# A change to a kernel

A Trainium2 kernel in Tile. Each change is traced through the code before it is run; then its result is given, and at the end why.

## The inputs

From the reference program:

~~~python
D_MODEL = 1024
BATCH = 1
SEQ = 1024
DEPTH = 1
HEAD_DIM = 64
D_MIX = D_MODEL
A_WIDTH = D_MIX // 4
A_HEADS = A_WIDTH // HEAD_DIM
B_WIDTH = D_MIX // 2
B_HEADS = B_WIDTH // HEAD_DIM
B_KV_HEADS = B_HEADS // 4
B_GROUP = B_HEADS // B_KV_HEADS
WINDOW = 128
C_WIDTH = D_MIX // 4
C_HEADS = C_WIDTH // HEAD_DIM
CHUNK = 64
D_FF = (11 * D_MODEL) // 4
CONV_WIDTH = 3
PLE_DIM = 256
ROPE_THETA = 10000.0
EPS = 1e-6
PART_SIZES = [A_WIDTH, A_WIDTH, A_WIDTH, A_WIDTH,
              B_WIDTH, B_KV_HEADS * HEAD_DIM, B_KV_HEADS * HEAD_DIM,
              C_WIDTH, C_WIDTH, C_WIDTH, C_WIDTH]
D_IN = int(sum(PART_SIZES))
SPLITS = [int(v) for v in np.cumsum(PART_SIZES)[:-1]]
kernel_name = "hybrid_hgrn2_swa_retention_trunk"
_drawn_inputs = setup_inputs
def setup_inputs(seed: int = 0) -> dict:
    key = jax.random.key(seed)
    ks = jax.random.split(key, 20)
    nrm = lambda k, shape, scale: jax.random.normal(k, shape, jnp.float32) * scale
    x = nrm(ks[0], (BATCH, SEQ, D_MODEL), 1.0)
    p = nrm(ks[1], (DEPTH, BATCH, SEQ, PLE_DIM), 1.0)
    offset = jax.random.randint(ks[2], (BATCH, 1), 0, 4096, dtype=jnp.int32)
    positions = (offset + jnp.arange(SEQ, dtype=jnp.int32)[None, :]).astype(jnp.int32)
    return {
        "x": x,
        "p": p,
        "positions": positions,
        "attn_norm": 1.0 + nrm(ks[3], (DEPTH, D_MODEL), 0.02),
        "w_in": nrm(ks[4], (DEPTH, D_MODEL, D_IN), D_MODEL ** -0.5),
        "hgrn_lb": nrm(ks[5], (DEPTH, A_WIDTH), 0.5),
        "hgrn_gnorm": 1.0 + nrm(ks[6], (DEPTH, A_WIDTH), 0.02),
        "attn_sinks": nrm(ks[7], (DEPTH, B_HEADS), 1.0),
        "w_out": nrm(ks[8], (DEPTH, D_MIX, D_MODEL), 0.5 * D_MIX ** -0.5),
        "ffn_norm": 1.0 + nrm(ks[9], (DEPTH, D_MODEL), 0.02),
        "w_gate": nrm(ks[10], (DEPTH, D_MODEL, D_FF), D_MODEL ** -0.5),
        "w_up": nrm(ks[11], (DEPTH, D_MODEL, D_FF), D_MODEL ** -0.5),
        "conv_w": nrm(ks[12], (DEPTH, CONV_WIDTH, D_FF), CONV_WIDTH ** -0.5),
        "conv_b": nrm(ks[13], (DEPTH, D_FF), 0.02),
        "w_down": nrm(ks[14], (DEPTH, D_FF, D_MODEL), 0.5 * D_FF ** -0.5),
        "ple_norm": 1.0 + nrm(ks[15], (DEPTH, D_MODEL), 0.02),
        "w_ple_gate": nrm(ks[16], (DEPTH, D_MODEL, D_MODEL), D_MODEL ** -0.5),
        "w_ple_proj": nrm(ks[17], (DEPTH, PLE_DIM, D_MODEL), 0.5 * PLE_DIM ** -0.5),
        "final_norm": 1.0 + nrm(ks[18], (D_MODEL,), 0.02),
    }
def setup_inputs(seed=0):
    import zlib
    import numpy as np
    out = dict(_drawn_inputs(seed))
    spreads = {}
    factors = {'attn_norm': 6.364,
     'hgrn_gnorm': 8.0,
     'attn_sinks': 200.0,
     'ffn_norm': 6.621,
     'conv_b': 21.901,
     'ple_norm': 200.0,
     'final_norm': 24.334,
     'p': 3.026,
     'w_ple_gate': 4.531,
     'w_ple_proj': 3.029}
    for name, (base, spread) in spreads.items():
        noise = np.random.default_rng([zlib.crc32(name.encode()), seed]).standard_normal(out[name].shape)
        drawn = base * np.exp(spread * noise) if base else spread * noise
        out[name] = __import__('jax').numpy.asarray(drawn.astype(out[name].dtype))
    for name, factor in factors.items():
        out[name] = (out[name] * factor).astype(out[name].dtype)
    return out
~~~

## The kernel

This version passes the check below. Parts that the changes do not touch are left out, as marked.

~~~python
import functools
from contextlib import ExitStack
import numpy as np
import concourse.bass as bass
import concourse.tile as tile
from concourse import mybir
from concourse._compat import with_exitstack
F32 = mybir.dt.float32
F32R = mybir.dt.float32r
I32 = mybir.dt.int32
U8 = mybir.dt.uint8
AF = mybir.ActivationFunctionType
ALU = mybir.AluOpType
AX = mybir.AxisListType
PSUM = bass.MemoryType.PSUM
P = 128
T = 1024
D = 1024
KD = D // P
NC = T // P
NF = 22
EPS = 1e-6
H2 = 512
LEVELS = (1, 2, 4, 8, 16, 32, 64)
PIECES = ((0, 512), (512, 768), (768, 1024))
NJ = NF // 2
DOWN = (1, 2, 6, 5, 7, 3, 4)
FT = ["af0", "aq0", "ai0", "af1", "aq1", "ai1", "ag0", "ck0", "cq0", "cv0", "ag1", "ck1", "cq1", "cv1",
      "bk", "bv", "bq0", "bq1", "bq2", "bq3", "cg0", "cg1"]
NS = 3
LATE = ("bq1", "bq2", "bq3", "cg0", "cg1")
C_G1, C_G2, C_G3, C_G4 = 0, 8, 16, 24
C_CW, C_CB, C_GN, C_LB = 32, 32 + 66, 32 + 88, 32 + 90
N_SM = 32 + 92
TWO_PI = 2.0 * np.pi
def _parts():
    parts, rest = [], TWO_PI
    for _ in range(3):
        m, e = np.frexp(rest)
        p = np.ldexp(np.round(m * 256.0), int(e) - 8)
        parts.append(float(p))
        rest -= p
    parts.append(float(np.float32(rest)))
    return parts
PI_PARTS = _parts()
MAGIC = float(1.5 * 2**23)
PI_IN = float(np.nextafter(np.float32(np.pi), np.float32(0)))
DBG = []
@with_exitstack
def trunk(ctx: ExitStack, tc: tile.TileContext, a, out, dbg):
    nc = tc.nc
    V, S, G, TE = nc.vector, nc.scalar, nc.gpsimd, nc.tensor
    cp = ctx.enter_context(tc.tile_pool(name="const", bufs=1))
    big = ctx.enter_context(tc.tile_pool(name="big", bufs=16))
    wp = ctx.enter_context(tc.tile_pool(name="wp", bufs=2))
    ps = ctx.enter_context(tc.tile_pool(name="ps", bufs=1, space=PSUM))
    def dump(name, t):
        if name in dbg:
            nc.sync.dma_start(dbg[name], t.bitcast(F32) if t.dtype == F32R else t)
    def pg(name):
        return ps.tile([P, H2], F32, tag="g", bufs=3, name=name)
    def b1(name):
        return ps.tile([P, H2], F32, tag="b1", bufs=5, name=name)
    def half(h):
        return slice(h * H2, (h + 1) * H2)
    def chunk(c):
        return slice(c * P, (c + 1) * P)
    def split_w(raw, shape, name, e=V):
        hi = wp.tile(shape, F32R, tag="whi", bufs=2, name=f"wh_{name}")
        S.copy(hi, raw)
        lo = wp.tile(shape, F32R, tag="wlo", bufs=2, name=f"wl_{name}")
        e.tensor_tensor(out=lo, in0=raw, in1=hi.bitcast(F32), op=ALU.subtract)
        return hi, lo
    def load_w(src, nk, name, n=P, e=V):
        with tc.high_priority(offset=3000):
            raw = wp.tile([P, nk, n], F32, tag="wraw", bufs=1, name=f"wr_{name}")
            nc.sync.dma_start(raw, src)
            return split_w(raw, [P, nk, n], name, e)
    def mm3(o, wh, wl, xh, xl, first, last, on=False):
        TE.matmul(o, wh, xh, start=first, stop=False, skip_group_check=on)
        TE.matmul(o, wh, xl, start=False, stop=False, skip_group_check=on)
        TE.matmul(o, wl, xh, start=False, stop=last, skip_group_check=on)
    ident = cp.tile([P, P], F32, name="ident")
    small = cp.tile([P, N_SM], F32, name="small")
    ones = cp.tile([P, 2], F32, name="ones")
    rs1 = cp.tile([P, T], F32, tag="rs", bufs=1, name="rs1")
    G.memset(ones, 1.0)
    def col(i):
        return small[:, i:i + 1]
    def rsqrt(y, v, n, pool):
        h = pool.tile([P, n], F32, tag="rq_h", bufs=2, name="rq_h")
        t = pool.tile([P, n], F32, tag="rq_t", bufs=2, name="rq_t")
        V.tensor_scalar(out=t.bitcast(I32), in0=v.bitcast(I32), scalar1=1, scalar2=None,
                        op0=ALU.logical_shift_right)
        V.tensor_scalar(out=y.bitcast(I32), in0=t.bitcast(I32), scalar1=-1.0, scalar2=float(0x5F3759DF),
                        op0=ALU.mult, op1=ALU.add)
        V.tensor_scalar(out=h, in0=v, scalar1=-0.5, scalar2=None, op0=ALU.mult)
        for _ in range(3):
            V.tensor_tensor(out=t, in0=y, in1=y, op=ALU.mult)
            V.tensor_tensor(out=t, in0=t, in1=h, op=ALU.mult)
            V.scalar_tensor_tensor(out=y, in0=t, scalar=1.5, in1=y, op0=ALU.add, op1=ALU.mult)
    def rms_sum(acc, cols, name, rest=None):
# ... lines 103 to 109 left out
        v = cp.tile([P, 8], F32, tag="rb_v", bufs=2, name=f"rb_v{name}")
        y = cp.tile([P, 8], F32, tag="rb_y", bufs=2, name=f"rb_y{name}")
# ... lines 112 to 114 left out
    def rms_spread(y, name):
        pb = b1(f"rb_{name}")
        n = y.shape[-1]
        for c in range(n):
            TE.matmul(pb[:, chunk(c)], y[:, c:c + 1].to_broadcast([P, P]), ident, start=True, stop=True)
        return pb[:, :n * P]
    def rms_bc(acc, rs, cols, name, rest=None):
        y = rms_sum(acc, cols, name, rest)
        n = y.shape[-1]
        for c0 in range(0, n, 4):
            m = min(4, n - c0)
            pb = rms_spread(y[:, c0:c0 + m], name)
            if rs is None:
                return pb
            S.copy(rs[:, cols.start + c0 * P:cols.start + (c0 + m) * P], pb)
    att = tc.tile_pool(name="att", bufs=1)
    ap = att.__enter__()
    lmask = ap.tile([P, 8, P], U8, name="lmask")
    rmask = ap.tile([P, 4, P], F32, name="rmask")
    qdec = ap.tile([P, 2, P], F32, name="qdec")
    kdec = ap.tile([P, 4], F32, name="kdec")
    wmask = ap.tile([P, P], F32, name="wmask")
    tmask = ap.tile([P, P], F32, name="tmask")
    rope = ap.tile([P, 2], F32, name="rope")
    sink = ap.tile([P, 8], F32, name="sink")
    nsink = ap.tile([P, 8], F32, name="nsink")
    xh, xl = [], []
    acc = ap.tile([P, T], F32, tag="zq", bufs=2, name="acc1")
    first = [[(pg if n * 2 + h < 3 else b1)(f"z_{FT[n]}{h}") for h in range(2)] for n in range(NS)]
    S.copy(ones[:, 1:2], ones[:, 0:1])
    idle = ap.tile([P, H2], F32, tag="st", bufs=2, name="idle")
# ... lines 146 to 150 left out
    with tc.high_priority(offset=100000):
        xs = [ap.tile([P, T], F32, tag="zg", bufs=4, name=f"x{k}") for k in range(4)]
        xs += [ap.tile([P, T], F32, tag=t, bufs=1, name=f"x{4 + k}") for k, t in enumerate(("ob", "zo"))]
        both = ap.tile([P, 2, T], F32, tag="ob2", bufs=1, name="x67")
        xs += [both[:, k, :] for k in range(2)]
        for k in range(KD):
            x = xs[k]
            hi = big.tile([P, T], F32R, tag="big", name=f"xh{k}")
            lo = big.tile([P, T], F32R, tag="big", name=f"xl{k}")
            if k % 2 == 0:
                raw = ap.tile([P, 2, NS * P], F32, tag=("s0", "s1", "kt", "zt")[k // 2], bufs=1, name=f"wr_s{k}")
# ... lines 162 to 172 left out
            else:
                sq = ap.tile([P, T], F32, tag="zv", bufs=2, name=f"sq{k}")
# ... lines 175 to 186 left out
    lm32 = ap.tile([P, 8, P], I32, tag="zF", bufs=1, name="lm32")
# ... lines 188 to 191 left out
    def project(name, post):
        wh, wl = load_w(a["w_in"][FT.index(name) - NS], KD, name, e=G if name in LATE else V)
        os = [pg(f"z_{name}{h}") for h in range(2)]
        steps = [(h, k) for h in range(2) for k in range(KD)]
        if name == FT[-1]:
            steps = [(h, k) for k in range(KD) for h in range(2)]
        for n, (h, k) in enumerate(steps):
            mm3(os[h], wh[:, k, :], wl[:, k, :], xh[k][:, half(h)], xl[k][:, half(h)], k == 0, k == KD - 1)
            if n % 4 == 3 and n < 2 * KD - 1:
                yield 2.6
        post(os)
        yield 2.6
# ... lines 204 to 206 left out
        def some():
            nonlocal owed
            while owed > 0:
                g = next(fill, None)
                if g is None:
                    break
                owed -= g
# ... lines 214 to 219 left out
    def scaled(dst, o):
        for h in range(2):
            V.tensor_tensor(out=dst[:, half(h)], in0=o[h], in1=rs1[:, half(h)], op=ALU.mult)
    def zt(name, tag, bufs):
        return ap.tile([P, T], F32, tag=tag, bufs=bufs, name=name)
    def plain(o, name, tag, bufs):
        t = zt(name, tag, bufs)
        scaled(t, o)
        return t
    def transposed(src, name, evac):
        for h in range(2):
            pt = b1(f"{name}{h}")
            for c in range(4):
                TE.transpose(pt[:, chunk(c)], src[:, chunk(h * 4 + c)], ident)
            evac(h, pt.rearrange("p (c d) -> p c d", c=4))
    def token_major(src, name, tag, bufs):
        t = ap.tile([P, NC, P], F32, tag=tag, bufs=bufs, name=name)
        transposed(src, "t" + name, lambda h, pt: S.copy(t[:, h * 4:h * 4 + 4, :], pt))
        return t
    def gate(o, name):
        g = plain(o, name, "zg", 4)
        for h in range(2):
            S.activation(o[h], g[:, half(h)], AF.Sigmoid)
            V.tensor_tensor(out=g[:, half(h)], in0=o[h], in1=g[:, half(h)], op=ALU.mult)
        return g
    def head_out(po, dst):
        pv = po.rearrange("p (c d) -> p c d", c=NC)
        sq = ap.tile([P, NC, 64], F32, tag="kt", bufs=1, name="hsq")
        S.square(sq, pv)
        v = ap.tile([P, NC], F32, tag="hv", bufs=2, name="hv")
        y = ap.tile([P, NC], F32, tag="hy", bufs=2, name="hy")
        V.tensor_reduce(out=v, in_=sq, axis=AX.X, op=ALU.add)
        V.tensor_scalar(out=v, in0=v, scalar1=1.0 / 64, scalar2=EPS, op0=ALU.mult, op1=ALU.add)
        rsqrt(y, v, NC, ap)
        V.tensor_tensor(out=dst.rearrange("p c (e d) -> p (c e) d", e=2), in0=pv,
                        in1=y[:, :, None].to_broadcast([P, NC, 64]), op=ALU.mult)
    def states(kt, vt, decay, name):
        st = ap.tile([P, NC, 2, 64], F32, tag="st", bufs=2, name=f"st{name}")
# ... lines 258 to 276 left out
        steps = states(kt, vt, decay, name)
# ... lines 278 to 290 left out
    def split(src, gain, name, e=V, parts=1):
        hi, lo = [big.tile([P, T], F32R, tag="big", name=x + name) for x in "hl"]
        for i in range(parts):
            c = slice(i * T // parts, (i + 1) * T // parts)
            if gain is None:
                S.copy(hi[:, c], src[:, c])
                e.tensor_tensor(out=lo[:, c], in0=src[:, c], in1=hi[:, c].bitcast(F32), op=ALU.subtract)
            else:
                S.mul(hi[:, c], src[:, c], gain)
                V.scalar_tensor_tensor(out=lo[:, c], in0=src[:, c], scalar=gain, in1=hi[:, c].bitcast(F32),
                                       op0=ALU.mult, op1=ALU.subtract)
        return hi, lo
    def gated(zo, g, gain, name):
        def evac(h, pt):
            gv = g[:, half(h)].rearrange("p (c d) -> p c d", c=4)
            if gain is None:
                V.tensor_tensor(out=gv, in0=pt, in1=gv, op=ALU.mult)
            else:
                V.scalar_tensor_tensor(out=gv, in0=pt, scalar=gain, in1=gv, op0=ALU.mult, op1=ALU.mult)
        transposed(zo.rearrange("p c d -> p (c d)"), "g" + name, evac)
        dump("mix" + name, g)
        return g
    lbt = ap.tile([P, 2], F32, name="lbt")
    oml = ap.tile([P, 2], F32, name="oml")
# ... lines 315 to 320 left out
    def hgrn_f(j, of):
        f = zt(f"f{j}", "zf", 1)
        k = zt(f"k{j}", "zk", 2)
        scaled(f, of)
        S.activation(k, f, AF.Sigmoid, scale=-1.0)
        S.activation(f, f, AF.Sigmoid)
        V.tensor_scalar(out=k, in0=k, scalar1=oml[:, j:j + 1], scalar2=None, op0=ALU.mult)
        V.tensor_scalar(out=f, in0=f, scalar1=oml[:, j:j + 1], scalar2=lbt[:, j:j + 1], op0=ALU.mult, op1=ALU.add)
        return f, k
    def hgrn_q(j, o):
        q = ap.tile([P, 2, 2, H2], F32, tag=("qs", "ob2")[j], bufs=1, name=f"q{j}")
        for hd in range(2):
            r = slice(hd * 64, hd * 64 + 64)
            G.memset(q[r, :, 1 - hd, :], 0.0)
        for h in range(2):
            for hd in range(2):
                r = slice(hd * 64, hd * 64 + 64)
                V.tensor_tensor(out=q[r, h, hd, :], in0=o[h][r], in1=rs1[r, half(h)], op=ALU.mult)
        return q
# ... lines 340 to 342 left out
        def odd(n, x):
            return x.rearrange("p e (b two m) -> p e b two m", two=2, m=LEVELS[n])[:, :, :, 1, :]
        def diagonal(h):
            for hd in range(2):
                r = slice(hd * 64, hd * 64 + 64)
                pt = b1(f"l{j}d{h}{hd}")
                for c in range(4):
                    tk = chunk(h * 4 + c)
                    TE.matmul(pt[:, chunk(c)], k[r, tk], q[r, h, hd, chunk(c)], start=True, stop=True)
                V.tensor_tensor(out=sT[hd][:, half(h)].rearrange("p (c t) -> p c t", c=4),
                                in0=pt.rearrange("p (c t) -> p c t", c=4),
                                in1=ident[:, None, :].to_broadcast([P, 4, P]), op=ALU.mult)
# ... lines 355 to 399 left out
    cosT = ap.tile([P, T], F32, name="cosT")
    sinT = ap.tile([P, T], F32, name="sinT")
# ... lines 402 to 424 left out
    def beside(work, side):
        side = iter(side)
        for t in work:
            yield t
            next(side, None)
        for _ in side:
            pass
    def roped(o, name, tag, bufs):
        z = zt(name, tag, bufs)
        t = zt("t" + name, "ob" if name in ("ck0", "cq0") else "zf", 1)
        for h in range(2):
            for i in range(4):
                j = i ^ 1
                S.copy(t[32 * j:32 * j + 32, half(h)], o[h][32 * i:32 * i + 32])
            V.tensor_tensor(out=z[:, half(h)], in0=o[h], in1=cosT[:, half(h)], op=ALU.mult)
        (G if name in LATE else V).tensor_tensor(out=t, in0=t, in1=sinT, op=ALU.mult)
        V.tensor_tensor(out=z, in0=z, in1=t, op=ALU.add)
        return z
    def retention(j, zo, k, q, v):
        sT = [zt(f"sc{j}{hd}", f"s{hd}", 1) for hd in range(2)]
        kt = ap.tile([P, NC, P], F32, tag="kt", bufs=1, name=f"kc{j}")
        def evac(h, pt):
            V.tensor_tensor(out=kt[:, h * 4:h * 4 + 4, :].rearrange("p c (e d) -> p c e d", e=2),
                            in0=pt.rearrange("p c (e d) -> p c e d", e=2),
                            in1=kdec[:, None, 2 * j:2 * j + 2, None].to_broadcast([P, 4, 2, 64]), op=ALU.mult)
# ... lines 450 to 467 left out
    def window(k, vt, heads):
        ks2, kl2 = k
        vd = ap.tile([P, NC, P], F32, tag="kt", bufs=1, name="vd")
        V.tensor_tensor(out=vd[:, :NC - 1, :], in0=vt[:, :NC - 1, :], in1=vt[:, 1:, :], op=ALU.subtract)
        todo = [(i, hd, n0) for i in range(4) for hd in range(2) for n0 in range(0, NC, 2)]
        live = {}
        def first(i, hd, n0):
            if hd == 0 and n0 == 0:
                live[i] = heads(i)
            if n0 == 0:
                live[i, hd] = [ap.tile([P, NC], F32, tag=t, bufs=2, name=f"{t}{i}{hd}") for t in ("bmx", "bden")]
# ... lines 479 to 484 left out
            pr = ap.tile([P, 2, P], F32, tag="pr", bufs=2, name=f"pr{i}{hd}{n0}")
# ... lines 486 to 503 left out
        def second(i, hd, n0, pr):
            tp = b1(f"tb{i}{hd}{n0}")
            pT = ap.tile([P, 2, 2, P], F32, tag="pT", bufs=3, name=f"pT{i}{hd}{n0}")
            for u in range(2):
                TE.transpose(tp[:, chunk(u)], pr[:, u, :], ident)
            tv = tp[:, :2 * P].rearrange("p (u t) -> p u t", u=2)
            S.copy(pT[:, 1, :, :], tv)
            V.tensor_tensor(out=pT[:, 0, :, :], in0=tv, in1=tmask[:, None, :].to_broadcast([P, 2, P]), op=ALU.mult)
            return pT
        def third(i, hd, n0, pT):
# ... lines 514 to 523 left out
            if n0 == NC - 2:
                mx, den = live[i, hd]
                hh = i + 4 * hd
                es = ap.tile([P, NC], F32, tag="bes", bufs=2, name=f"es{i}{hd}")
# ... lines 528 to 542 left out
    def window_out(i, zo):
        hi = big.tile([P, T], F32R, tag="big", name=f"hmb{i}")
        lo = big.tile([P, T], F32R, tag="big", name=f"lmb{i}")
        def evac(h, pt):
            pt = pt.rearrange("p c d -> p (c d)")
            S.copy(hi[:, half(h)], pt)
            V.tensor_tensor(out=lo[:, half(h)], in0=pt, in1=hi[:, half(h)].bitcast(F32), op=ALU.subtract)
        transposed(zo.rearrange("p c d -> p (c d)"), f"mb{i}", evac)
        dump(f"mixb{i}", hi)
        return hi, lo
    with tc.high_priority(offset=100000):
        rms_bc(acc, rs1, slice(0, T), "x")
    got = {}
    def keep(name, fn):
        def post(o):
            got[name] = fn(o)
        return project(name, post)
    def tiles_of(*gens):
        for g in gens:
            yield from g
    def value(n, tag="zt", bufs=1):
        return keep(n, lambda o: plain(o, n, tag, bufs))
    def rot(n, tag):
        return keep(n, lambda o: roped(o, n, tag, 2))
    def gates(n):
        return keep(n, lambda o: gate(o, n))
    def out_tile(n, tag="zo"):
        return ap.tile([P, NC, P], F32, tag=tag, bufs=1, name=n)
    def gain(j):
        return small[:, C_GN + j:C_GN + j + 1]
    mix = {}
    def mix_tile(name, z, gate, gain):
        mix[name] = gated(z, got[gate], gain, name)
        yield 0.9
# ... lines 577 to 589 left out
    zc = [out_tile(f"oc{j}", ("zo", "zF")[j]) for j in range(2)]
    mixed_in(retention(0, zc[0], got["ck0"], got["cq0"], got["cv0"]),
             tiles_of(rot("ck1", "zk"), mix_tile("a1", z, "ag1", gain(1)), rot("cq1", "zq"), value("cv1")), 1, 5.0)
    mixed_in(retention(1, zc[1], got["ck1"], got["cq1"], got["cv1"]),
             tiles_of(rot("bk", "zk"), value("bv"), rot("bq0", "zq")), 1)
    vb = token_major(got["bv"], "vb", "zv", 2)
    kl2 = [ap.tile([P, T], F32R, tag="st", bufs=2, name=f"kl{hd}") for hd in range(2)]
    ks2 = [ap.tile([P, T], F32R, tag=f"s{hd}", bufs=1, name=f"kh{hd}") for hd in range(2)]
    for hd in range(2):
        r = slice(hd * 64, hd * 64 + 64)
        for x in (0, 64):
            S.copy(ks2[hd][x:x + 64], got["bk"][r])
        for x in (0, 64):
            V.tensor_tensor(out=kl2[hd][x:x + 64], in0=got["bk"][r], in1=ks2[hd][r].bitcast(F32), op=ALU.subtract)
    zb = [None] * 4
    def heads(i):
        q = []
        qs = ap.tile([P, 2, T], F32R, tag="qs", bufs=1, name=f"qs{i}")
        for hd in range(2):
            r = slice(hd * 64, hd * 64 + 64)
            o = slice(64 - hd * 64, P - hd * 64)
            t = qs[:, hd, :]
            S.copy(t[r], got[f"bq{i}"][r])
            V.tensor_tensor(out=t[o], in0=got[f"bq{i}"][r], in1=t[r].bitcast(F32), op=ALU.subtract)
            q.append(t)
        if i == 1:
            both = ap.tile([P, 2, NC, P], F32, tag="ob2", bufs=1, name="ob12")
            zb[1:3] = [both[:, x, :, :] for x in range(2)]
        elif i != 2:
            zb[i] = ap.tile([P, NC, P], F32, tag="zt" if i else "ob", bufs=1, name=f"ob{i}")
# ... lines 620 to 623 left out
    mh += [window_out(i, zb[i]) for i in range(4)]
    mh += [split(gated(zc[j], got[f"cg{j}"], None, f"c{j}"), None, f"c{j}") for j in range(2)]
    att.__exit__(None, None, None)
    fp = ctx.enter_context(tc.tile_pool(name="ffn", bufs=1))
    dp = ctx.enter_context(tc.tile_pool(name="spill", bufs=1, space=bass.MemoryType.DRAM))
    BUFS = {"hx": 6, "r": 8, "gs": 1, "cv": 1, "us": 2, "w4": 1, "w5": 1, "ws": 3}
    def f4(tag, name, shape=(P, T), dt=F32):
        if tag == "big":
            return big.tile(list(shape), dt, tag="big", name=name)
        if tag in ("wraw", "whi", "wlo"):
            return wp.tile(list(shape), dt, tag=tag, bufs=1 if tag == "wraw" else 2, name=name)
        return fp.tile(list(shape), dt, tag=tag, bufs=BUFS[tag], name=name)
    def two(tile_):
        return tile_.rearrange("p (a t) -> p a t", a=2)
    def hl(hi, lo, src, e=V):
        S.copy(hi, src)
        e.tensor_tensor(out=lo, in0=src, in1=hi.bitcast(F32), op=ALU.subtract)
    def sum_squares(acc, src, first, cols=slice(0, T), tag="us", e=G):
        if first:
            S.square(acc[:, cols], src[:, cols])
        else:
            sq = f4(tag, "sq2")
            S.square(sq[:, cols], src[:, cols])
            e.tensor_tensor(out=acc[:, cols], in0=acc[:, cols], in1=sq[:, cols], op=ALU.add)
    r_dram = [dp.tile([P, T], F32, name=f"rd{d}") for d in range(KD)]
    pp_dram = [dp.tile([KD, P, H2], F32, name=f"ppd{h}") for h in range(2)]
    he_dram = [dp.tile([P, H2], F32, name=f"hed{j}") for j in range(NJ)]
    ho_dram = [dp.tile([P, T], F32, name=f"hod{j}") for j in range(NJ)]
    ta_dram = [dp.tile([P, T], F32, name=f"tad{j}") for j in range(NJ)]
    tb_dram = [dp.tile([P, T], F32, name=f"tbd{j}") for j in range(NJ)]
    s_dram = [dp.tile([4, P, H2], F32, name=f"sd{j}") for j in range(NJ)]
    B = {n: [None] * 4 for n in range(1, 8)}
    acc2 = f4("ws", "acc2")
    r = [f4("r", f"r{d}") for d in range(KD)]
    pT = []
    wpp = []
    def load_raw(src, name, n):
        with tc.high_priority(offset=3000):
            raw = f4("wraw" if n < 3 else ("w4", "w5", "wraw")[n % 3], f"wr_{name}", (P, KD, P))
            nc.sync.dma_start(raw, src)
            return split_w(raw, [P, KD, P], name)
    def out_tile_half(d, h):
        wh, wl = load_raw(a["w_out"][d], f"wo{d}{h}", 8 * h + d)
        c = half(h)
        nc.sync.dma_start(r[d][:, c], a["xT"][d][:, c])
        o = pg(f"o{d}{h}")
        for k in range(KD):
            mm3(o, wh[:, k, :], wl[:, k, :], mh[k][0][:, c], mh[k][1][:, c], k == 0, k == KD - 1)
        V.tensor_tensor(out=r[d][:, c], in0=o, in1=r[d][:, c], op=ALU.add)
        G.dma_start(r_dram[d][:, c], r[d][:, c])
        sum_squares(acc2, r[d], d == 0, c, tag="ws", e=G if d < KD - 2 else V)
    def norm(d, h, rs):
        c = half(h)
        V.scalar_tensor_tensor(out=r[d][:, c], in0=r[d][:, c], scalar=col(C_G2 + d), in1=rs, op0=ALU.mult, op1=ALU.mult)
    def first_halves(rs):
        for j in range(4):
            t = f4("hx", f"b1{j}", (P, 2, 2, H2), F32R)
            for i in range(2):
                norm(j + 4 * i, 0, rs)
                hl(t[:, 0, i, :], t[:, 1, i, :], r[j + 4 * i][:, half(0)])
                B[1 + i][j] = (t[:, 0, i, :], t[:, 1, i, :])
    def load_p():
        for h in range(2):
            raw = f4(("gs", "cv")[h], f"p{h}", (P, 2, H2))
            nc.sync.dma_start(raw, a["pT"][:, :, half(h)])
            t = f4("hx", f"pT{h}", (P, 2, 2, H2), F32R)
            hl(t[:, 0], t[:, 1], raw)
            pT.append(t)
    for d in range(KD):
# ... lines 693 to 703 left out
    for n, (h, i, d) in enumerate((h, i, d) for h in range(2) for i in range(2) for d in range(4)):
        hi, lo = wpp[i]
# ... lines 706 to 708 left out
        if d % 2 == 0:
            st = f4(("gs", "cv", "us")[n // 2 % 3], f"pst{n}", (P, 2, H2))
        S.copy(st[:, d % 2, :], o)
        if d % 2:
# ... lines 713 to 719 left out
    def form(n, j, src, tag):
        t = f4(tag, f"b{n}{j}", (P, 2, H2), F32R)
        hl(t[:, 0], t[:, 1], src)
        B[n][j] = (t[:, 0], t[:, 1])
    def minus(out, x, y):
        V.tensor_tensor(out=out, in0=x, in1=y, op=ALU.subtract)
    def weights_up_1(f):
        g = f4("ws" if f == 2 else "w5" if f > 2 and f % 2 else "wraw", f"wg{f}")
        nc.sync.dma_start(g.rearrange("p (k c) -> p k c", k=KD), a["w_gu"][f, 0])
        hi, lo = [f4(t, f"{t}g{f}", dt=F32R) for t in ("whi", "wlo")]
        hl(hi, lo, g)
        return g, {n + 1: (hi[:, half(n)], lo[:, half(n)]) for n in range(2)}
# ... lines 732 to 734 left out
        def put(src, ns, hi, lo):
            hl(hi, lo, src)
            for i, n in enumerate(ns):
                A[n] = (hi[:, half(i)], lo[:, half(i)])
# ... lines 739 to 748 left out
    class Unit:
        def __init__(self, f, A):
            self.f, self.A = f, A
            self.bank = {}
        def prod(self, n):
            to = {2: "a", 5: "d", 3: "d"}.get(n, "b")
            first = to not in self.bank
            if first:
                self.bank[to] = (pg if to == "a" else b1)(f"g{to}{self.f}")
            wh, wl = [x.rearrange("p (k c) -> p k c", k=4) for x in self.A[n]]
            for k in range(4):
                xh, xl = B[n][k]
                mm3(self.bank[to], wh[:, k, :], wl[:, k, :], xh, xl, first and k == 0, k == 3, not first)
        def early(self):
            self.prod(1)
            self.prod(2)
        def rest(self):
            f, bank = self.f, self.bank
            gs, cv, us = [f4(t, f"{t}{f}") for t in ("gs", "cv", "us")]
            g0, g1 = [gs[:, half(i)] for i in range(2)]
            u0, u1 = [us[:, half(i)] for i in range(2)]
            def w(j):
                return col(C_CW + 3 * f + j)
            def copy(out, to):
                S.copy(out, bank[to])
            def plus(out, to):
                V.tensor_tensor(out=out, in0=bank[to], in1=out, op=ALU.add)
            def conv():
                S.activation(cv, gs, AF.Identity, bias=col(C_CB + f), scale=w(2))
                V.scalar_tensor_tensor(out=cv[:, 1:], in0=gs[:, :T - 1], scalar=w(1), in1=cv[:, 1:],
                                       op0=ALU.mult, op1=ALU.add)
                V.scalar_tensor_tensor(out=cv[:, 2:], in0=gs[:, :T - 2], scalar=w(0), in1=cv[:, 2:],
                                       op0=ALU.mult, op1=ALU.add)
                S.activation(cv, cv, AF.Gelu_apprx_tanh)
# ... lines 783 to 785 left out
            if f == 0:
                self.prod(5)
                copy(u1, "d")
                self.prod(3)
                copy(g1, "d")
# ... lines 791 to 793 left out
                self.prod(7)
                plus(u1, "b")
            else:
                if f > 2:
                    s1 = fp.tile([P, H2], F32, tag="s1", bufs=1, name=f"s1{f}")
                    self.prod(1)
                    copy(s1, "b")
                    self.prod(5)
                    copy(u1, "d")
                self.prod(6)
                copy(g1, "b")
# ... lines 805 to 807 left out
                else:
                    self.prod(5)
                    copy(u1, "d")
                self.prod(7)
                plus(u1, "b")
                self.prod(3)
                plus(g1, "d")
                conv()
            self.prod(4)
            V.tensor_tensor(out=u0, in0=bank["b"], in1=cv[:, half(0)], op=ALU.mult)
            V.tensor_tensor(out=u1, in0=u1, in1=cv[:, half(1)], op=ALU.mult)
            j = f // 2
            if f % 2 == 0:
                G.dma_start(he_dram[j], u1)
                even.append(us)
                return
            G.dma_start(ho_dram[j], us)
            e0, e1 = [even[j][:, half(i)] for i in range(2)]
            t1, t2 = [cv[:, half(i)] for i in range(2)]
            minus(t1, e0, e1)
            minus(t2, u0, t1)
            G.dma_start(ta_dram[j], cv)
            minus(e0, u0, e0)
            minus(e1, u1, t2)
            G.dma_start(tb_dram[j], even[j])
    def sums_down(n):
        j, c = n // 2, slice(n % 2 * 256, n % 2 * 256 + 256)
        t = cp.tile([P, 4, 256], F32, tag="rs", bufs=1, name=f"sd{n}")
        G.dma_start(t, a["w_dn"][j][:, :, c].rearrange("b p c -> p b c"))
        a11, a12, a21, a22 = [t[:, i, :] for i in range(4)]
        V.tensor_tensor(out=a22, in0=a21, in1=a22, op=ALU.add)
        minus(a21, a11, a21)
        minus(a11, a22, a11)
        minus(a12, a12, a11)
        G.dma_start(s_dram[j][:, :, c].rearrange("b p c -> p b c"), t)
    even = []
    lft = [t[:, half(0)] for t in r]
    rgt = [t[:, half(1)] for t in r]
    with tc.high_priority(offset=3000):
        raw, A0 = weights_up_1(0)
        weights_up_2(0, raw, A0)
    for j in range(4):
        norm(j, 1, rs2)
        minus(lft[j], rgt[j], lft[j])
        form(5, j, lft[j], "big")
    with tc.high_priority(offset=3000):
        raw, A1 = weights_up_1(1)
        raw2, A2 = weights_up_1(2)
    for j in range(4):
        norm(j + 4, 1, rs2)
        form(3, j, rgt[j + 4], "big")
    for j in range(4):
        minus(lft[j], rgt[j + 4], lft[j])
        form(6, j, lft[j], "big")
    for j in range(4):
        minus(rgt[j], rgt[j + 4], rgt[j])
        form(7, j, rgt[j], "big")
    for j in range(4):
        minus(lft[j + 4], lft[j + 4], lft[j])
        form(4, j, lft[j + 4], "r")
    units = [Unit(0, A0), Unit(1, A1), Unit(2, A2)]
    for x in units:
        x.early()
    weights_up_2(1, raw, A1)
    units[0].rest()
    units[1].rest()
    with tc.high_priority(offset=150):
        weights_up_2(2, raw2, A2)
    units[2].rest()
    for f in range(3, NF):
        with tc.high_priority(offset=3000):
            raw, A = weights_up_1(f)
            weights_up_2(f, raw, A)
        sums_down(f - 3)
        Unit(f, A).rest()
    for n in range(NF - 3, NF):
        sums_down(n)
    steps = [(i, j) for i in DOWN for j in range(NJ)]
    raws = {}
    def operands(i, j):
        w = a["w_dn"][j]
        x = {1: w[0], 2: w[1], 4: w[3], 6: s_dram[j][0], 3: s_dram[j][1], 7: s_dram[j][2], 5: s_dram[j][3]}[i]
        y = {1: he_dram[j], 2: ho_dram[j][:, half(1)], 3: ho_dram[j][:, half(0)], 5: ta_dram[j][:, half(0)],
             6: ta_dram[j][:, half(1)], 7: tb_dram[j][:, half(0)], 4: tb_dram[j][:, half(1)]}[i]
        return x, y
    def parts(g):
        with tc.high_priority(offset=300):
            if g % 2 == 0:
                raws[g // 2] = f4("hx", f"hr{g}", (P, 4, H2))
                for x in range(4 * (g // 2), min(len(steps), 4 * (g // 2) + 4)):
                    nc.sync.dma_start(raws[g // 2][:, x % 4, :], operands(*steps[x])[1])
            n = min(2, len(steps) - 2 * g)
            rw = f4("ws" if g % 2 else "wraw", f"wdr{g}", (P, 2, H2))
            for x in range(n):
                nc.sync.dma_start(rw[:, x, :], operands(*steps[2 * g + x])[0])
            got = []
            for raw, tags in ((rw, ("whi", "wlo")), (raws[g // 2][:, g % 2 * 2:g % 2 * 2 + 2, :], ("big", "big"))):
                hi, lo = [f4(t, f"{c}{t}d{g}", (P, 2, H2), F32R) for c, t in zip("hl", tags)]
                hl(hi[:, :n], lo[:, :n], raw[:, :n])
                got.append((hi, lo))
        return got
    r = [None] * KD
    r2 = []
    gs3 = {}
    acc3 = []
    TAGS3 = [("r", "r")] * 4 + [("gs", "cv"), ("us", "us"), ("w4", "w5"), ("big", "big")]
    def residual(i):
        t = f4("hx", f"rr{i}", (P, 2, T))
        for d in (2 * i, 2 * i + 1):
            r[d] = t[:, d % 2, :]
            nc.sync.dma_start(r[d], r_dram[d])
        r2.append(t)
    def done(d, h):
        c = half(h)
        if not acc3:
            acc3.append(f4("ws", "acc3"))
        if d == (0 if h else 4):
            S.square(acc3[0][:, c], r[d][:, c])
        else:
            sq = fp.tile([P, H2], F32, tag="s1", bufs=1, name=f"sq{d}{h}")
            S.square(sq, r[d][:, c])
            V.tensor_tensor(out=acc3[0][:, c], in0=acc3[0][:, c], in1=sq, op=ALU.add)
        if d not in gs3:
            gs3[d] = [f4(t, f"{c}p{d}", dt=F32R) for t, c in zip(TAGS3[d], "hl")]
        hi, lo = gs3[d]
        S.mul(hi[:, c], r[d][:, c], col(C_G3 + d))
        V.scalar_tensor_tensor(out=lo[:, c], in0=r[d][:, c], scalar=col(C_G3 + d), in1=hi[:, c].bitcast(F32),
                               op0=ALU.mult, op1=ALU.subtract)
    wpg = {}
    def gate_weights(d):
        with tc.high_priority(offset=300 if d > 2 else 0):
            raw = f4("us" if d < 3 else "ws" if d % 2 else "wraw", f"wpg{d}")
            nc.sync.dma_start(raw.rearrange("p (k c) -> p k c", k=KD), a["w_pg"][d])
            tags = ("whi", "wlo") if d in (3, 4) else ("big", "big")
            hi, lo = [f4(t, f"{c}pg{d}", dt=F32R) for t, c in zip(tags, "hl")]
            hl(hi, lo, raw)
            wpg[d] = [x.rearrange("p (k c) -> p k c", k=KD) for x in (hi, lo)]
    TO = {1: (0, 1), 6: (0, 0), 7: (4, 0), 4: (4, 1), 2: (0, 1), 5: (4, 0), 3: (0, 0)}
    DONE = {2: (0, 1), 7: (4, 0), 3: (0, 0), 4: (4, 1)}
    got = {}
    bank = {}
    for n, (i, j) in enumerate(steps):
        if n % 2 == 0:
            got[n // 2] = parts(n // 2)
        if n == 4:
            for x in range(4):
                residual(x)
        (wh, wl), (xh, xl) = got[n // 2]
        to = "y" if i in (2, 5, 3) else "x"
        new = i in (1, 2, 5)
        if new and j == 0:
            bank[to] = [(pg if (d < 2 if to == "y" else d == 0) else b1)(f"d{i}{d}") for d in range(4)]
        for d in range(4):
            mm3(bank[to][d], wh[:, n % 2, d * P:d * P + P], wl[:, n % 2, d * P:d * P + P], xh[:, n % 2, :],
                xl[:, n % 2, :], new and j == 0, j == NJ - 1, not new)
        if j == NJ - 1:
            d0, h = TO[i]
            for d in range(4):
                V.tensor_tensor(out=r[d0 + d][:, half(h)], in0=bank[to][d], in1=r[d0 + d][:, half(h)], op=ALU.add)
            if i in DONE:
                d0, h = DONE[i]
                for d in range(4):
                    done(d0 + d, h)
            if i in (2, 6, 5):
                gate_weights((2, 6, 5).index(i))
    for d in range(3, KD):
        gate_weights(d)
    rs3 = cp.tile([P, T], F32, tag="rs", bufs=1, name="rs3")
    acc4 = []
    def embed(n, t0, t1, before):
        c = slice(t0, t1)
        w = t1 - t0
        ogs, pts = [], []
        def gate_in(d):
            t = f4("big", f"pt{d}{n}")[:, :w]
            V.tensor_tensor(out=t, in0=ogs[d], in1=rs3[:, c], op=ALU.mult)
            S.activation(t, t, AF.Sigmoid)
            V.tensor_tensor(out=t, in0=pts[d // 2][:, d % 2, :], in1=t, op=ALU.mult)
            V.tensor_tensor(out=r[d][:, c], in0=r[d][:, c], in1=t, op=ALU.add)
            if d < KD - 1:
                sum_squares(acc4[0], r[d], d == 0, c, "ws", V)
            else:
                V.tensor_tensor(out=t, in0=r[d][:, c], in1=r[d][:, c], op=ALU.mult)
                last_sq.append(t)
            S.mul(r[d][:, c], r[d][:, c], col(C_G4 + d))
        for d in range(KD):
            if d % 2 == 0:
                with tc.high_priority(offset=200):
                    t = f4("hx", f"ppt{d}{n}", (P, 2, w))
                    h = t0 // H2
                    G.dma_start(t, pp_dram[h][d:d + 2, :, t0 - h * H2:t1 - h * H2].rearrange("d p t -> p d t"))
                    pts.append(t)
            g0, g1 = wpg[d]
# ... lines 1001 to 1003 left out
            ogs.append(og)
            if n == 0 and d == 0:
                rms_bc(acc3[0], rs3, half(0), "p0")
                acc4.append(f4("ws", "acc4"))
            if n == 0 and d == 4:
                rms_bc(acc3[0], rs3, half(1), "p1")
            if n and d == 1:
                before()
            if d:
                gate_in(d - 1)
        gate_in(KD - 1)
    def finish(n, t0, t1):
        c = slice(t0, t1)
        w = t1 - t0
        pb = rms_bc(acc4[0][:, c], None, slice(0, w), f"f{n}", last_sq[n])
        for d in range(0, KD, 2):
            V.tensor_tensor(out=r2[d // 2][:, :, c], in0=r2[d // 2][:, :, c],
                            in1=pb[:, None, :].to_broadcast([P, 2, w]), op=ALU.mult)
            nc.sync.dma_start(out[d:d + 2, :, c].rearrange("d p t -> p d t"), r2[d // 2][:, :, c])
    last_sq = []
    before = None
    for n, (t0, t1) in enumerate(PIECES):
        embed(n, t0, t1, before)
        before = functools.partial(finish, n, t0, t1)
    before()
INV_FREQ = [float.fromhex(s) for s in (
# ... lines 1030 to 1034 left out
def constants():
    t = np.arange(P)
    s = t[:, None]
    lm = np.zeros((P, 8, P), np.int32)
    for n, m in enumerate(LEVELS):
        lm[:, n + 1, :] = (s // (2 * m) == t // (2 * m)) & (s // m % 2 == 0) & (t // m % 2 == 1)
    gam = 1.0 - 2.0 ** (-5.0 - np.arange(4))
    rel = np.maximum(t - s, 0)
    rm = np.stack([np.where(t >= s, 0.125 * g ** rel, 0.0) for g in gam], 1)
    qd = np.zeros((P, 2, P))
    for j in range(2):
        for hd in range(2):
            qd[hd * 64:hd * 64 + 64, j, :] = gam[2 * j + hd] ** (t + 1.0)
    kd = 0.125 * gam[None, :] ** (127.0 - s)
    own = np.where(t <= s, 0.0, -1.0e30)
    lm[:, 0, :] = t > s
    tm = s > t
    ro = np.zeros((P, 2))
    ro[:, 0] = np.tile(INV_FREQ, 4)
    ro[:, 1] = np.where(t % 64 < 32, -1.0, 1.0)
    f = np.float32
    return {"ident": np.eye(P, dtype=f), "lmask": lm, "rmask": rm.astype(f),
            "qdec": qd.astype(f), "kdec": kd.astype(f), "wmask": own.astype(f), "tmask": tm.astype(f),
            "rope": ro.astype(f)}
def columns():
    base = dict(aq=0, af=256, ai=512, ag=768, bq=1024, bk=1536, bv=1664, cq=1792, ck=2048, cv=2304, cg=2560)
    cols = []
    for n in FT:
        b = base[n[:2]]
        if n[:2] == "bq":
            i = int(n[2])
            cols += list(range(b + 64 * i, b + 64 * i + 64)) + list(range(b + 64 * (i + 4), b + 64 * (i + 4) + 64))
        else:
            o = 128 * int(n[2]) if len(n) > 2 else 0
            cols += list(range(b + o, b + o + 128))
    return np.array(cols)
def mix_rows():
    def b(i):
        return [*range(256 + 64 * i, 320 + 64 * i), *range(512 + 64 * i, 576 + 64 * i)]
    return np.array([*range(0, 256), *b(0), *b(1), *b(2), *b(3), *range(768, 1024)])
def tiles(w):
    k, n = w.shape
    return w.reshape(k // P, P, n // P, P).transpose(2, 1, 0, 3)
def pairs(w):
    k, n = w.shape
    return w.reshape(k // (2 * P), 2, P, n).transpose(0, 2, 1, 3)
def cols(v):
    return v.reshape(-1, P).T
def layout(x, p, positions, attn_norm, w_in, hgrn_lb, hgrn_gnorm, attn_sinks, w_out, ffn_norm, w_gate, w_up, conv_w,
           conv_b, w_down, ple_norm, w_ple_gate, w_ple_proj, final_norm):
    cw = conv_w[0].reshape(3, NF, P).transpose(2, 1, 0).reshape(P, 3 * NF)
    a = {
        "xT": x[0].T.reshape(KD, P, T),
        "pT": p[0, 0].T.reshape(2, P, T).transpose(1, 0, 2),
        "pos": positions.reshape(1, T),
        "w_in": tiles(w_in[0][:, columns()])[NS:],
        "w_first": pairs(w_in[0][:, columns()[:NS * P]]),
        "w_out": tiles(w_out[0][mix_rows()]),
        "w_gu": np.stack([tiles(w_gate[0]), tiles(w_up[0])], 1),
        "w_pg": tiles(w_ple_gate[0]),
        "w_pp": tiles(w_ple_proj[0]).reshape(2, 4, P, 2, P).transpose(0, 2, 1, 3, 4).reshape(2, P, 8, P),
        "sinks": attn_sinks.reshape(1, 8),
        "small": np.concatenate([cols(attn_norm[0]), cols(ffn_norm[0]), cols(ple_norm[0]), cols(final_norm), cw,
                                 cols(conv_b[0]), cols(hgrn_gnorm[0]), cols(hgrn_lb[0])], 1),
    }
    a["w_dn"] = w_down[0].reshape(NJ, 2, P, 2, H2).transpose(0, 3, 1, 2, 4).reshape(NJ, 4, P, H2)
    a.update(constants())
    return {n: np.ascontiguousarray(v) for n, v in a.items()}
def kernel(**inputs):
    import concourse.bacc as _bacc
    from concourse.bass_utils import run_bass_kernel_spmd as _run
    nc = _bacc.Bacc("TRN2", target_bir_lowering=False, num_devices=1)
    arrays = layout(**{n: np.asarray(v) for n, v in inputs.items()})
    aps = {n: nc.dram_tensor(n, v.shape, mybir.dt.from_np(v.dtype), kind="ExternalInput").ap()
           for n, v in arrays.items()}
    out = nc.dram_tensor("out", (KD, P, T), F32, kind="ExternalOutput").ap()
    dbg = {n: nc.dram_tensor("dbg_" + n, s, F32, kind="ExternalOutput").ap() for n, s in DBG}
    with tile.TileContext(nc) as tc:
        trunk(tc, aps, out, dbg)
    r = _run(nc, [arrays], core_ids=[0])
    y = r.results[0]["out"]
    return np.ascontiguousarray(y.reshape(D, T).T).reshape(1, T, D)
~~~

## The check

Each version is built for the chip and then run in the instruction-level simulator with its race detector on. The run must end, and the outputs must be finite and agree with the reference within bounds. A version can fail by a data race, a semaphore race, a deadlock, NaN or inf, wrong values, a read of memory that it has not written, or a refusal by the build. The simulator fills memory that was never written with NaN and refuses most reads of bytes that still belong to an earlier tile. Tile gives a tile its slot at its first write; tiles of one tag take their slots in the order in which the code first writes them, while other ready work may be reordered; a deadlock over slots is found when the kernel is built.

## Change 1, to the kernel above

~~~diff
--- before.py
+++ after.py
@@ -647,11 +647,9 @@
             e.tensor_tensor(out=acc[:, cols], in0=acc[:, cols], in1=sq[:, cols], op=ALU.add)
     r_dram = [dp.tile([P, T], F32, name=f"rd{d}") for d in range(KD)]
     pp_dram = [dp.tile([KD, P, H2], F32, name=f"ppd{h}") for h in range(2)]
-    he_dram = [dp.tile([P, H2], F32, name=f"hed{j}") for j in range(NJ)]
-    ho_dram = [dp.tile([P, T], F32, name=f"hod{j}") for j in range(NJ)]
-    ta_dram = [dp.tile([P, T], F32, name=f"tad{j}") for j in range(NJ)]
-    tb_dram = [dp.tile([P, T], F32, name=f"tbd{j}") for j in range(NJ)]
-    s_dram = [dp.tile([4, P, H2], F32, name=f"sd{j}") for j in range(NJ)]
+    he_dram = dp.tile([NJ, P, H2], F32, name="hed")
+    ho_dram, ta_dram, tb_dram = [dp.tile([NJ, P, T], F32, name=n) for n in ("hod", "tad", "tbd")]
+    s_dram = dp.tile([4, NJ, P, H2], F32, name="sd")
     B = {n: [None] * 4 for n in range(1, 8)}
     acc2 = f4("ws", "acc2")
     r = [f4("r", f"r{d}") for d in range(KD)]
@@ -818,10 +816,9 @@
             V.tensor_tensor(out=u1, in0=u1, in1=cv[:, half(1)], op=ALU.mult)
             j = f // 2
             if f % 2 == 0:
-                G.dma_start(he_dram[j], u1)
+                sent[f] = G.dma_start(he_dram[j], u1)
                 even.append(us)
                 return
-            G.dma_start(ho_dram[j], us)
             e0, e1 = [even[j][:, half(i)] for i in range(2)]
             t1, t2 = [cv[:, half(i)] for i in range(2)]
             minus(t1, e0, e1)
@@ -829,18 +826,20 @@
             G.dma_start(ta_dram[j], cv)
             minus(e0, u0, e0)
             minus(e1, u1, t2)
-            G.dma_start(tb_dram[j], even[j])
+            G.dma_start(ho_dram[j], us)
+            sent[f] = G.dma_start(tb_dram[j], even[j])
     def sums_down(n):
         j, c = n // 2, slice(n % 2 * 256, n % 2 * 256 + 256)
         t = cp.tile([P, 4, 256], F32, tag="rs", bufs=1, name=f"sd{n}")
-        G.dma_start(t, a["w_dn"][j][:, :, c].rearrange("b p c -> p b c"))
+        with tc.issue_after(sent[min(n + 2, NF - 1)].ins):
+            G.dma_start(t, a["w_dn"][:, j, :, c].rearrange("b p c -> p b c"))
         a11, a12, a21, a22 = [t[:, i, :] for i in range(4)]
         V.tensor_tensor(out=a22, in0=a21, in1=a22, op=ALU.add)
         minus(a21, a11, a21)
         minus(a11, a22, a11)
         minus(a12, a12, a11)
-        G.dma_start(s_dram[j][:, :, c].rearrange("b p c -> p b c"), t)
-    even = []
+        G.dma_start(s_dram[:, j, :, c].rearrange("b p c -> p b c"), t)
+    even, sent = [], {}
     lft = [t[:, half(0)] for t in r]
     rgt = [t[:, half(1)] for t in r]
     with tc.high_priority(offset=3000):
@@ -884,25 +883,30 @@
         sums_down(n)
     steps = [(i, j) for i in DOWN for j in range(NJ)]
     raws = {}
-    def operands(i, j):
-        w = a["w_dn"][j]
-        x = {1: w[0], 2: w[1], 4: w[3], 6: s_dram[j][0], 3: s_dram[j][1], 7: s_dram[j][2], 5: s_dram[j][3]}[i]
-        y = {1: he_dram[j], 2: ho_dram[j][:, half(1)], 3: ho_dram[j][:, half(0)], 5: ta_dram[j][:, half(0)],
-             6: ta_dram[j][:, half(1)], 7: tb_dram[j][:, half(0)], 4: tb_dram[j][:, half(1)]}[i]
-        return x, y
+    wd = a["w_dn"]
+    OPERANDS = {1: (wd[0], he_dram), 2: (wd[1], ho_dram[:, :, half(1)]), 4: (wd[3], tb_dram[:, :, half(1)]),
+                6: (s_dram[0], ta_dram[:, :, half(1)]), 3: (s_dram[1], ho_dram[:, :, half(0)]),
+                7: (s_dram[2], tb_dram[:, :, half(0)]), 5: (s_dram[3], ta_dram[:, :, half(0)])}
+    def load_steps(t, x0, n, which):
+        x = x0
+        while x < x0 + n:
+            i, j = steps[x]
+            m = min(x0 + n - x, NJ - j)
+            nc.sync.dma_start(t[:, x - x0:x - x0 + m, :], OPERANDS[i][which][j:j + m].rearrange("j p t -> p j t"))
+            x += m
+    LAST = 6 * NJ // 2
     def parts(g):
         with tc.high_priority(offset=300):
             if g % 2 == 0:
                 raws[g // 2] = f4("hx", f"hr{g}", (P, 4, H2))
-                for x in range(4 * (g // 2), min(len(steps), 4 * (g // 2) + 4)):
-                    nc.sync.dma_start(raws[g // 2][:, x % 4, :], operands(*steps[x])[1])
+                load_steps(raws[g // 2], 2 * g, min(4, len(steps) - 2 * g), 1)
             n = min(2, len(steps) - 2 * g)
-            rw = f4("ws" if g % 2 else "wraw", f"wdr{g}", (P, 2, H2))
-            for x in range(n):
-                nc.sync.dma_start(rw[:, x, :], operands(*steps[2 * g + x])[0])
+            rw = f4(("wraw", "ws", "ws")[g % 3], f"wdr{g}", (P, 2, H2))
+            load_steps(rw, 2 * g, n, 0)
+            tags = ("whi", "wlo") if g < 2 or g >= LAST and (g - LAST) % 3 else ("r", "r") if g < LAST else ("big", "big")
             got = []
-            for raw, tags in ((rw, ("whi", "wlo")), (raws[g // 2][:, g % 2 * 2:g % 2 * 2 + 2, :], ("big", "big"))):
-                hi, lo = [f4(t, f"{c}{t}d{g}", (P, 2, H2), F32R) for c, t in zip("hl", tags)]
+            for raw, ts in ((rw, tags), (raws[g // 2][:, g % 2 * 2:g % 2 * 2 + 2, :], ("big", "big"))):
+                hi, lo = [f4(t, f"{c}{'wh'[len(got)]}d{g}", (P, 2, H2), F32R) for c, t in zip("hl", ts)]
                 hl(hi[:, :n], lo[:, :n], raw[:, :n])
                 got.append((hi, lo))
         return got
@@ -946,12 +950,14 @@
     DONE = {2: (0, 1), 7: (4, 0), 3: (0, 0), 4: (4, 1)}
     got = {}
     bank = {}
+    todo = []
     for n, (i, j) in enumerate(steps):
         if n % 2 == 0:
             got[n // 2] = parts(n // 2)
-        if n == 4:
-            for x in range(4):
-                residual(x)
+        if n in (4, 6, 12, 15):
+            residual((4, 6, 12, 15).index(n))
+        if n > 5 * NJ and todo or todo and j % 2:
+            done(*todo.pop(0))
         (wh, wl), (xh, xl) = got[n // 2]
         to = "y" if i in (2, 5, 3) else "x"
         new = i in (1, 2, 5)
@@ -965,11 +971,11 @@
             for d in range(4):
                 V.tensor_tensor(out=r[d0 + d][:, half(h)], in0=bank[to][d], in1=r[d0 + d][:, half(h)], op=ALU.add)
             if i in DONE:
-                d0, h = DONE[i]
-                for d in range(4):
-                    done(d0 + d, h)
+                todo += [(DONE[i][0] + d, DONE[i][1]) for d in range(4)]
             if i in (2, 6, 5):
                 gate_weights((2, 6, 5).index(i))
+    for x in todo:
+        done(*x)
     for d in range(3, KD):
         gate_weights(d)
     rs3 = cp.tile([P, T], F32, tag="rs", bufs=1, name="rs3")
@@ -1097,7 +1103,7 @@
         "small": np.concatenate([cols(attn_norm[0]), cols(ffn_norm[0]), cols(ple_norm[0]), cols(final_norm), cw,
                                  cols(conv_b[0]), cols(hgrn_gnorm[0]), cols(hgrn_lb[0])], 1),
     }
-    a["w_dn"] = w_down[0].reshape(NJ, 2, P, 2, H2).transpose(0, 3, 1, 2, 4).reshape(NJ, 4, P, H2)
+    a["w_dn"] = w_down[0].reshape(NJ, 2, P, 2, H2).transpose(3, 1, 0, 2, 4).reshape(4, NJ, P, H2)
     a.update(constants())
     return {n: np.ascontiguousarray(v) for n, v in a.items()}
 def kernel(**inputs):
~~~

### Trace

1. Hunks in order.
 - DRAM spill tiles: five per-`j` lists become `he_dram`, `ho_dram`, `ta_dram`, `tb_dram` with leading NJ, and `s_dram` `[4, NJ, P, H2]`.
 - `rest`: the DMA of `u1` is recorded in `sent[f]`; the `ho_dram` DMA moves below the subtractions; the `tb_dram` DMA is recorded.
 - `sums_down`: its load is put behind `sent[min(n + 2, NF - 1)]`; `w_dn` and `s_dram` indices are swapped to match.
 - `operands` becomes `OPERANDS` and `load_steps`, which loads runs of `j` in one DMA.
 - `parts`: `rw` cycles over `wraw`, `ws`, `ws`; the weight hi/lo pair takes `whi`/`wlo`, `r`/`r` or `big`/`big` by `g`.
 - Main down loop: `residual` is spread over n = 4, 6, 12, 15; `done` is queued in `todo` and popped one per step; leftovers run after the loop.
 - `layout`: `w_dn` becomes `[4, NJ, P, H2]`.

2. Layout of `w_dn`. The reshape gives axes (j, e, p, s, c). The old transpose (0, 3, 1, 2, 4) gave (j, s, e, p, c), block index 2s+e. The new one (3, 1, 0, 2, 4) gives (s, e, j, p, c), again block 2s+e first, then j. `a["w_dn"][:, j, :, c]` is therefore the same `[4, P, 256]` slice as before. `wd[0]`, `wd[1]`, `wd[3]` match the old `w[0]`, `w[1]`, `w[3]`. `OPERANDS` agrees with the old dictionaries for each of the seven products: 6 with s0 and ta right, 3 with s1 and ho left, 7 with s2 and tb left, 5 with s3 and ta left. Values hold.

3. Moved `ho_dram` store. Does anything overwrite `us` between the old and new place? The lines between write `t1`, `t2` (in `cv`), and `e0`, `e1` (in `even[j]`). `u0`, `u1` are only read. The bytes stored are unchanged.

4. `sent` keys. At f = 3, `sums_down(0)` reads `sent[2]`, set by `units[2].rest()`. At f = 21, `sums_down(18)` reads `sent[20]`. After the loop n = 19, 20, 21 read `sent[21]`. Every key exists, and each is on the same Pool queue and earlier in the code, so the extra edge points backwards. The `.ins` of the returned object is not shown elsewhere in the printed lines.

5. `load_steps`. At g = 0: x0 = 0, n = 4, j = 0, m = min(4, 11) = 4, one DMA. At x0 = 8: steps 8, 9, 10 give m = 3, then step 11 (i = 2, j = 0) gives m = 1. The last even g is 38: x0 = 76, min(4, 77 - 76) = 1. For g = 38, `rw` takes n = min(2, 1) = 1. All indices stay inside.

6. `residual`. `rr0`, `rr1` are created at n = 4, 6 and first needed when i = 1 ends at n = 10. `rr2`, `rr3` at n = 12, 15 are first needed at the end of i = 5, n = 43 (`TO[5]` is (4, 0)). Tag `hx` has six slots; four residuals leave two for the `hr` tiles, as before. No fault found.

7. Tag `r`: who now holds its eight slots? `BUFS` gives `"r": 8`, unchanged. Among the first writers in code order are `r0`..`r7`, then the four `b4` tiles, and later, from `parts`, a new pair for each g from 2 to 32. With `LAST = 6 * NJ // 2` = 33, the expression gives `whi`/`wlo` for g < 2, and `("r", "r")` for 2 ≤ g < 33. The old `r` tiles were last read by the `form` lines, and `b4` by the last unit's `prod(4)`, so early pairs get slots: g = 2, 3, 4 take them and return them after their two steps of matmuls.

8. Other users of `r`: `TAGS3 = [("r", "r")] * 4 + ...` is untouched, and `done` allocates `gs3[d] = [f4(t, ...) ... TAGS3[d]]` the first time it sees d. For d = 0..3 that is 8 tiles, exactly the tag's slot count. When? `DONE[2]` is (0, 1), and i = 2 is second in `DOWN`, ending at n = 21. There `todo` gets (0,1), (1,1), (2,1), (3,1).

9. Popping by hand. n = 22: j = 0, and n > 55 is false, so nothing. n = 23: j = 1, `done(0, 1)`; `S.mul(hi[:, c], ...)` takes two `r` slots. n = 25: `done(1, 1)`, four held. n = 27: `done(2, 1)`, six held. n = 28: `parts(14)` takes the remaining two once g = 13's matmuls have ended. n = 29: `done(3, 1)` needs two and gets them after the step 28 and 29 matmuls release g = 14's pair. Now all eight slots belong to `gs3[0..3]`. n = 30: `parts(15)` asks for two more `r` tiles, and likewise for every g up to 32.

10. Can any `gs3[0..3]` tile be freed before then? Its other half is written by `done(d, 0)`, queued by `DONE[3]` = (0, 0) when i = 3 ends at n = 65. That `done` reads `r[d][:, half(0)]`, which the vector addition at n = 65 updates from the banks filled by i = 3's matmuls, whose weights come from `parts(27)` to `parts(32)`. Those pairs use tag `r` as well and come after g = 15 in the tag's order. So g = 15 waits for a slot of `gs3`, while `gs3`'s last known write waits on matmuls that need g = 15 and later. Lines 1001 to 1003, which are left out, can only add later readers.

11. Could reordering escape it? Tiles of one tag are first written in code order, so `gs3[3]` is placed before g = 15's pair. Raising priority by 300 in `parts` cannot put the pair ahead of it. The four `b4` slots are already counted among the eight. In the earlier version the weight pair always used `whi`/`wlo`, so `gs3` could hold `r` with no rival; that separation is what the new tag choice removes.

12. Remaining places, briefly. `ws` has three slots: `acc3` holds one from n = 23, leaving two for `wdr`. At g ≥ 33 with g = 33, 36 the pair uses `big`, and `whi`/`wlo` otherwise; these come after the blockage. DRAM read-after-write between spills and loads goes by Tile's tracked dependencies.

13. Weighing. Values, indices and orders check out; the cycle over tag `r` holds on every schedule, since eight long-lived `gs3` tiles fill eight slots before g = 15. The build's slot allocation should find it, before anything runs. Forecast: deadlock.

Verdict before the run: it deadlocks (chance of passing: 4 in 100).

### Result

The version deadlocked.

~~~text
DeadlockException: Deadlock detected!
Tile wdr18_8177 (needed by I-8178, InstDMACopy from kernel.py::895) is waiting for a slot of tag 'wraw' of pool 'wp' (bufs=1); all of that tag's slots are held by wdr15_8055.
Tile wdr19_8211 (needed by I-8212, InstDMACopy from kernel.py::895) is waiting for a slot of tag 'ws' of pool 'ffn' (bufs=3); all of that tag's slots are held by acc3_7910, wdr16_8092, wdr17_8141.
Tile hr24_8395 (needed by I-8396, InstDMACopy from kernel.py::895) is waiting for a slot of tag 'hx' of pool 'ffn' (bufs=6); all of that tag's slots are held by hr20_8245, hr22_8325, rr0_7551, rr1_7588, rr2_7707, rr3_7756.
Tile hhd21_8287 (needed by I-8289, InstTensorCopy from kernel.py::639) is waiting for a slot of tag 'big' of pool 'big' (bufs=16); all of that tag's slots are held by hhd15_8061, hhd16_8099, hhd17_8147, hhd18_8183, hhd19_8217, hhd20_8253, hpg0_7884, hpg1_8121, lhd15_8062, lhd16_8100, lhd17_8148, lhd18_8184, lhd19_8218, lhd20_8254, lpg0_7885, lpg1_8122.
Tile hwd15_8057 (needed by I-8059, InstTensorCopy from kernel.py::639) is waiting for a slot of tag 'r' of pool 'ffn' (bufs=8); all of that tag's slots are held by hp0_7912, hp1_7955, hp2_7996, hp3_8039, lp0_7913, lp1_7956, lp2_7997, lp3_8040.
If the tiles on a line above must be live at the same time, raise bufs= for their tag or give some of them another tag.
  line 1118, in kernel: with tile.TileContext(nc) as tc:
~~~

## Trying a fix

Steps 9 and 10 found this: the message's last tile line has `hwd15` waiting on tag `r`, bufs=8, all held by `hp0`..`hp3` and `lp0`..`lp3`. The waits for `wraw`, `ws`, `hx` and `big` are backlog behind it. The weight pairs must leave `r` before n = 23.

~~~diff
--- before.py
+++ after.py
@@ -895,5 +895,5 @@
             nc.sync.dma_start(t[:, x - x0:x - x0 + m, :], OPERANDS[i][which][j:j + m].rearrange("j p t -> p j t"))
             x += m
-    LAST = 6 * NJ // 2
+    LAST = NJ
     def parts(g):
         with tc.high_priority(offset=300):
~~~

Pairs g = 2 to 10 serve steps 4 to 21 and return their `r` slots before `done(0, 1)` at n = 23. From g = 11 on, pairs use `whi`/`wlo`, or `big` every third time. In `big` the lasting tiles are six from `gate_weights` and two from `gs3[7]`; a step's two pairs add four, so 12 of 16. `ws` and `hx` also fit in code order. The remaining risk is a fault beyond the build, such as in the merged spill DMAs. Chance of passing: 88 in 100.

The patched version passed the check.

The run confirms that the build places all slots and the outputs agree; the patched version was not run on a chip. It cures the fault, but gives up tag `r` for g = 11 to 32, 22 of 31 weight pairs. "must leave `r` before n = 23" is too strong: g = 11 to 14 still got slots in the failing version, and `gs3` could have been moved instead. `TAGS3` is that other place.

## Why change 1 failed

The deciding rule is among the check's stated ones: tiles of one tag take their slots in code order, so a raised priority in `parts` cannot carry a later pair past an earlier tile. Before the change the weight pairs kept to `whi`/`wlo`, so no weight pair in the down loop competed with `gs3[0..3]` for the slots of tag `r`.

On a chip. The build stops while the instructions are being ordered, so no program exists and nothing reaches a chip.

The trace in hindsight. No step that the forecast rests on is false. At least three details are off and change no count. In step 1, `done` is popped once per step only from n = 56; before that it is popped only at odd j, as step 9 counts. In step 7, `r4` to `r7` are also read and rewritten by `minus(lft[j + 4], lft[j + 4], lft[j])`, which is the last read of `r0` to `r3` too. In step 9, `S.mul` takes one `r` slot, for `hi`, and the vector line after it takes the other, for `lo`. Steps 7 to 11 decided it. Step 4 left `.ins` on the returned DMA open; the build got as far as tile slots, so that line was accepted. The hidden lines of `embed` were rightly set aside, as they can only add later readers. The values of steps 2 and 3 were first run in the patched version, whose outputs agreed with the reference within bounds.

To carry over. When temporary tiles are moved onto a tag that other tiles already fill, count the slots held by the long-lived ones and find what their last use, read or write, waits for. If they leave too few slots free and that use needs a later tile of the same tag, the build deadlocks.
